# A change to a kernel

A Trainium2 kernel in raw Bass. Each change is traced through the code before it is run; then its result is given, and at the end why.

## The inputs

From the reference program:

~~~python
D_MODEL = 1024
BATCH = 1
SEQ = 1024
DEPTH = 1
CHUNK = 64
Q_BLOCK = 128
PLE_DIM = 256
D_FF = 4 * D_MODEL
EPS = 1e-6
GLA_HEADS = 4
GLA_DK = D_MODEL // 16
GLA_DV = D_MODEL // 8
GLA_GATE_RANK = 16
GLA_TAU = 16.0
GLA_WIDTH = GLA_HEADS * GLA_DV
MLA_HEADS = 8
MLA_NOPE = 64
MLA_ROPE = 32
MLA_V = 64
MLA_QK = MLA_NOPE + MLA_ROPE
MLA_Q_RANK = 256
MLA_KV_RANK = 128
MLA_WIDTH = MLA_HEADS * MLA_V
ROPE_THETA = 10000.0
D_MIX = GLA_WIDTH + MLA_WIDTH
IN_SPLITS = (GLA_HEADS * GLA_DK, GLA_HEADS * GLA_DK, GLA_WIDTH, GLA_GATE_RANK,
             GLA_WIDTH, MLA_Q_RANK, MLA_KV_RANK, MLA_ROPE)
D_IN = (GLA_HEADS * GLA_DK * 2 + GLA_WIDTH * 2 + GLA_GATE_RANK
        + MLA_Q_RANK + MLA_KV_RANK + MLA_ROPE)
POOL_WINDOWS = (2, 4, 8, 16)
N_POOL_GROUPS = len(POOL_WINDOWS)
POOL_WIDTH = D_MODEL // 2
POOL_GC = POOL_WIDTH // N_POOL_GROUPS
HEAD_DIM = 64
N_Q_HEADS = (D_MODEL // 2) // HEAD_DIM
N_KV_HEADS = 2
GROUP = N_Q_HEADS // N_KV_HEADS
WINDOW = 128
BLOCK = 128
def setup_inputs(seed=0):
    out = dict(first_inputs(seed))
    for name, value in second_inputs(seed + 1).items():
        if name != "x":
            out[name + "_2"] = value
    return out
def setup_inputs(seed=0):
    import zlib
    import numpy as np
    out = dict(_drawn_inputs(seed))
    spreads = {}
    factors = {'gla_gate_b': 2.89,
     'mla_q_norm': 6.879,
     'mla_kv_norm': 3.632,
     'qk_norm_q': 6.492,
     'qk_norm_k': 6.408,
     'ple_norm': 14.731,
     'b_ple_gate': 14.937,
     'b_in_2': 4.556,
     'attn_sinks_2': 8.0,
     'gla_gate_w2': 3.274,
     'gla_out_norm': 3.25}
    for name, (base, spread) in spreads.items():
        noise = np.random.default_rng([zlib.crc32(name.encode()), seed]).standard_normal(out[name].shape)
        drawn = base * np.exp(spread * noise) if base else spread * noise
        out[name] = __import__('jax').numpy.asarray(drawn.astype(out[name].dtype))
    for name, factor in factors.items():
        out[name] = (out[name] * factor).astype(out[name].dtype)
    return out
~~~

## The kernel

This version passes the check below. Parts that the changes do not touch are left out, as marked.

~~~python
import math
from contextlib import ExitStack
import concourse.bass as bass
import numpy as np
from concourse import mybir
F32 = mybir.dt.float32
F32R = mybir.dt.float32r
I32 = mybir.dt.int32
ACT = mybir.ActivationFunctionType
ALU = mybir.AluOpType
AX_X = mybir.AxisListType.X
P = 128
S = 1024
# ... lines 14 to 16 left out
WIN = S // P
EPS = 1e-6
CHUNK = 64
GH, GDK, GDV, GRANK = 4, 64, 128, 16
NCH = S // CHUNK
MH, NOPE, ROPE, QKD = 8, 64, 32, 96
LEVELS = [32, 16, 8, 4, 2, 1]
LAST_LEVEL = len(LEVELS) - 1
GLA_STEPS = [(0, 0), (1, 0)] + [(pr, lv) for pr in range(2) for lv in range(1, len(LEVELS))]
QBLOCKS = [(pr, qt, par) for pr in range(MH // 2) for qt in range(WIN) for par in range(2)]
# ... lines 27 to 29 left out
B_PP, B_WIN, B_WOUT, B_UP1, B_GATE, B_WIN2, B_MIXG, B_WO2 = 0, 2, 18, 26, 30, 38, 48, 72
# ... lines 31 to 94 left out
def build(nc, t):
    ctx = ExitStack()
    with ctx:
        base = (nc.sbuf_base + 31) // 32 * 32
        nc.bump_sbuf(int(207.75 * 1024) + base - nc.sbuf_base)
        def at(name, shape, kb, dt=F32):
            return nc.alloc_sbuf_tensor_at(name, shape, dt, offset=base + int(kb * 1024))
        def sem(name):
            return ctx.enter_context(nc.semaphore(name))
        XB, PB, QB_, WB, TB, RB, CB = 0, 32, 96, 160, 184, 192, 204
# ... lines 105 to 108 left out
        w_hi, w_lo = at("w_hi", [P, 2, 1024], WB + 8, F32R), at("w_lo", [P, 2, 1024], WB + 16, F32R)
# ... lines 110 to 122 left out
        Z = at("Z", [P, 16, S], QB_)
        VT = at("VT", [P, WIN, 512], XB)
        Bc, E = at("Bc", [P, 2, S], XB + 16), at("E", [P, 2, S], XB + 24)
        EX = [E, at("EX1", [P, 2, S], PB + 56)]
        KE = [at("KE0", [P, 2, S], TB), at("KE1", [P, 2, S], WB)]
        QE = [at("QE0", [P, 2, WIN, 2, CHUNK], QB_ + 40), at("QE1", [P, 2, WIN, 2, CHUNK], PB + 48)]
        reset = at("reset", [P, S], RB + 4)
        gw2 = at("gw2", [P, 256], RB + 8)
        lmask = at("lmask", [P, len(LEVELS), CHUNK], RB + 10.5, I32)
# ... lines 132 to 142 stand in the diff
        head_gate = [E[:, 0, :], E[:, 1, :], Bc[:, 0, :], Bc[:, 1, :]]
        LSQ = at("LSQ", [P, 3, S], XB)
        LRT = at("LRT", [P, 2, S], XB + 16)
        QT = at("QT", [P, MH, S], XB)
        KT = at("KT", [P, MH, S], WB)
        VA = at("VA", [P, WIN, 512], PB)
        Qtok, Ktok = at("Qtok", [P, 2, MH, QKD], PB + 32), at("Ktok", [P, 2, MH, QKD], PB + 38)
        PT = at("PT", [P, 2, WIN, 2 * P], PB + 32)
# ... lines 151 to 160 left out
        stat, rot = at("stat", [P, 92], CB + 3), at("rot", [P, 2, 2, 16], CB + 3.375)
        invf, gdiag = at("invf", [P, 16], CB + 3.625), at("gdiag", [P, 2, ROPE], RB + 9)
        dots = stat[:, 0:32]
        kr2, ksum = stat[:, 0:8], [stat[:, 8:16], stat[:, 16:24]]
# ... lines 165 to 228 left out
        ps = ctx.enter_context(nc.psum_tensor("ps", [P, 8, HALF], F32))
        def banks(a, n):
            return ps[:, a:a + n, :].rearrange("p a b -> p (a b)")
        w_landed = [sem("w_landed0"), sem("w_landed1")]
        w_hi_done, w_lo_done = sem("w_hi_done"), sem("w_lo_done")
        mm_done, evac_done = sem("mm_done"), sem("evac_done")
# ... lines 235 to 238 left out
        p_landed, cst_landed, ones_set = sem("p_landed"), sem("cst_landed"), sem("ones_set")
# ... lines 240 to 248 left out
        DOT, WIDE = 2, 1
        m = {n: sem("lat_" + n) for n in ("stat", "r", "lat", "sq", "ln")}
        g["qk"], g["diag"] = m["lat"], m["ln"]
        QK_MADE, DIAG = 4, 2
# ... lines 253 to 261 left out
        n4 = {n: sem("post_" + n) for n in ("sq", "sum", "stat", "ln", "r", "scaled", "added")}
        n5 = {n: sem("res_" + n) for n in ("hi", "ready", "sq", "sum", "stat", "ln", "r")}
        ff = {n: sem("ff_" + n) for n in ("raw0", "raw1", "sum", "hi", "lo", "mm", "first", "out", "relu", "square",
# ... lines 265 to 303 left out
        def pair_low_no(x, p, j):
            first = low_no(x, 4, 0)
            if j == 6:
                return first + 14 + 7 * p
            return first + j if p == 0 else first + 15 + 7 * (p - 1) + j
# ... lines 309 to 318 left out
        def level_bank(n):
            return (0, 3)[n] if n < 2 else 2 * ((n + 1) % 2)
        LEVEL_ORDER = (0, 1, 3, 8, 2, 4, 5, 6, 7, 9, 10, 11)
        EARLY_LEVELS = 5
# ... lines 323 to 328 stand in the diff
        def bc(ap, shape):
            return ap.to_broadcast(shape)
        class Link:
            def __init__(self, eng, steps):
                self.eng, self.steps, self.n = eng, steps, 0
            def __call__(self, ins):
                ins.then_inc(self.steps, 1)
# ... lines 336 to 359 left out
        def _(sp):
            def load(b, turn, n, slot, rows_back=0):
                if not (isinstance(b, int) and b < 2):
                    sp.wait_ge(w_lo_done, b - 1)
# ... lines 364 to 465 left out
        def _(pool):
# ... lines 467 to 471 left out
            pool.memset(ones[:, :], 1.0).then_inc(ones_set, 1)
            pool.memset(eps_c, EPS).then_inc(ones_set, 1)
            pool.memset(one_c, 1.0).then_inc(ones_set, 1)
            pool.memset(halfpi_c, math.pi / 2).then_inc(ones_set, 1)
            link(pool.memset(head_pick, 0.0))
            for par in range(2):
                link(pool.memset(head_pick[64 * par:64 * par + 64, par:par + 1], GDK ** -0.5))
            pool.sem_inc(ones_set, 2)
# ... lines 480 to 487 left out
            pool.dma_start(lmask[:, :, :], t["lmask"]).then_inc(g["consts"], 16)
            pool.wait_ge(stat_done, 1)
            link(pool.memset(reset[:, :], 1.0))
            pool.memset(reset[:, :].rearrange("p (c k) -> p c k", k=CHUNK)[:, :, 0:1], 0.0).then_inc(g["cum"], 1)
# ... lines 492 to 500 stand in the diff
            heads_of = t["w_uq"].rearrange("(h p) (k d) -> p k h d", p=P, k=2)
            for k in range(2):
                pool.dma_start(wq[:, k, :].rearrange("p (h d) -> p h d", d=QKD), heads_of[:, k]).then_inc(mha["w"], 16)
            pool.dma_start(wkv[:, 0, :].rearrange("p (h d) -> p h d", d=NOPE), t["w_uk"].rearrange("(h p) d -> p h d", p=P))\
# ... lines 505 to 507 left out
            def spill(f, slot, cols=slice(0, S)):
# ... lines 509 to 560 left out
            for n in range(DT):
                pool.wait_ge(evac_done, B_WOUT + n + 1)
# ... lines 563 to 595 left out
            pool.memset(kpad[:, 0:P], 0.0).then_inc(s["zero"], 1)
            pool.memset(vpad[:, 0, :], 0.0).then_inc(s["zero"], 1)
            pool.memset(swk[:, :], 0.0).then_inc(s["zero"], 1)
            pool.memset(swq[:, :, :], 0.0).then_inc(s["zero"], 1)
            pool.wait_ge(s["zero"], 4)
# ... lines 601 to 607 left out
            for g_ in range(16):
                pool.wait_ge(evac_done, B_MIXG + g_ + 1)
# ... lines 610 to 638 left out
        def _(act):
# ... lines 640 to 642 left out
            def w_high(b, turn, slot):
# ... lines 644 to 646 left out
                act.activation(w_hi[:, slot, :], w_stage[:, slot, :], ACT.Copy).then_inc(w_hi_done, 1)
# ... lines 648 to 653 left out
            def square(src, norm, n, waited=False):
                if not waited:
                    square_free(norm, n)
                act.activation(sqs[:, :], src, ACT.Square).then_inc(sq_done, 1)
            def one(ap, n):
                return ap[:, n:n + 1] if isinstance(n, int) else ap[:, bass.ds(n, 1)]
            def high(hi, src, cbase, n):
                settle()
                act.activation(tile(hi, n), src, ACT.Copy, scale=one(col, n + cbase)).then_inc(operand_hi, 1)
            def inverse_root(norm, users_done):
                if users_done is not None:
                    act.wait_ge(evac_done, users_done)
# ... lines 666 to 671 left out
            for k in range(2):
                act.wait_ge(p_tile_landed[k], 16)
                act.activation(p_hi[:, k, :], p_f[:, k, :], ACT.Copy).then_inc(operand_hi, 1)
            w_high(1, 0, 1)
            act.wait_ge(cst_landed, 32)
            def pp_out(n):
                act.wait_ge(pp_mm, n + 1)
                act.activation(ppout[:, n, :], banks(2 * (n % 4), 2), ACT.Copy).then_inc(pp_evac_odd, 1)
# ... lines 680 to 682 left out
            def first_square(k):
                if k >= 3:
                    act.wait_ge(ssq_done, k - 1)
                act.activation(first_sq[k % 3], X[:, k, :], ACT.Square).then_inc(sq_done, 1)
# ... lines 687 to 712 left out
            split(B_WIN + 2, 2)
            act.wait_ge(operand_ready, O_WOUT)
            act.wait_ge(evac_done, B_WIN + 3)
            for z in range(3):
                act.activation(LSQ[:, z, :], Z[:, z, :], ACT.Square).then_inc(m["sq"], 1)
            split(B_WIN + 4, 4)
            act.wait_ge(m["stat"], 2)
            for a, width in ((0, 256), (1, 128)):
                act.activation(LRT[:, a, :], banks(4 + 2 * a, 2), ACT.Ln, scale=1.0 / width, bias=eps_c).then_inc(m["ln"], 1)
# ... lines 722 to 727 left out
            split(B_WIN + 8, 4)
            next_high(B_WIN + 12, B_WIN // 2 + 6, 0)
            act.wait_ge(g["lin"], 2)
            link(act.activation(E[:, :, :], KE[0][:, :, :], ACT.Abs))
            link(act.activation(E[:, :, :], E[:, :, :], ACT.Exp, scale=-1.0))
            act.activation(E[:, :, :], E[:, :, :], ACT.Ln, bias=one_c).then_inc(g["soft"], 1)
            next_high(B_WIN + 13, B_WIN // 2 + 6, 1)
# ... lines 735 to 742 stand in the diff
            next_high(B_WIN + 14, B_WIN // 2 + 7, 0)
            act.wait_ge(g["cum"], 4)
            act.activation(decay.rearrange("p (a c) -> p a c", a=2),
                           Bc[:, :, :].rearrange("p a (c k) -> p a c k", k=CHUNK)[:, :, :, CHUNK - 1],
                           ACT.Exp, scale=1.0 / 16).then_inc(g["exps"], 1)
            act.wait_ge(g["kdec"], 1)
            act.activation(KE[0][:, :, :], KE[0][:, :, :], ACT.Exp, scale=1.0 / 16).then_inc(g["exps"], 1)
            def level(n):
                pr, lv = GLA_STEPS[n]
                act.wait_ge(g["lexp"], LEVEL_ORDER.index(n) + 1)
                e = EX[lv % 2][:, pr, :]
                if lv == LAST_LEVEL:
                    e = e.rearrange("p (n s) -> p n s", s=2)[:, :, 1]
                act.activation(e, e, ACT.Exp, scale=1.0 / 16).then_inc(g["exps"], 1)
            level(0)
            level(1)
            for j in range(4):
                act.wait_ge(g["tr"], WIN + j + 1)
                act.activation(KDT[:, 2 * j:2 * j + 2, :].rearrange("p a b -> p (a b)"), ps[:, 4 + j, :], ACT.Copy).then_inc(g["trc"], 1)
# ... lines 762 to 767 stand in the diff
                    for par in range(2):
                        i = 2 * (pr * WIN + w) + par
                        ins = act.activation(SC[:, par, pr, w, :], ident[:, :], ACT.Copy, scale=dots[:, i:i + 1])
                return ins
            def blocks_out(n):
                pr, lv = GLA_STEPS[n]
                size = LEVELS[lv]
                act.wait_ge(g["lmm"], level_mm_no(n))
                act.wait_ge(g["diag"], DIAG + 2 + pr)
                for first in range(0, P, 2 * size):
                    ins = act.activation(SC[first:first + size, :, pr, :, first + size:first + 2 * size],
# ... lines 779 to 787 stand in the diff
                level(n)
                if n == 4:
                    blocks_out(2)
                    diagonal(1, range(WIN)).then_inc(g["diag"], 1)
                    blocks_out(1)
                if n == 9:
                    blocks_out(7)
            def heads_out(pr):
                act.wait_ge(g["out"], pr + 1)
                o = banks(4, 4).rearrange("p (c b t) -> p b c t", b=2, t=CHUNK)
                for hp in range(2):
                    act.activation(head_raw[2 * pr + hp].rearrange("p (c t) -> p c t", t=CHUNK), o[:, hp], ACT.Copy).then_inc(g["oraw"], 1)
                for hp in range(2):
                    act.activation(SQG[pr][:, hp, :].rearrange("p (c t) -> p c t", t=CHUNK), o[:, hp], ACT.Square).then_inc(g["sq"], 1)
            heads_out(0)
            act.wait_ge(g["lk"], len(GLA_STEPS))
            for h in range(GH):
                act.activation(head_gate[h], Z[:, 12 + h, :], ACT.Sigmoid).then_inc(g["sig"], 1)
            act.wait_ge(g["nst"], 1)
            for h in range(2):
                act.activation(head_root[h], banks(2 * h, 2), ACT.Ln, scale=1.0 / GDV, bias=eps_c).then_inc(g["ln"], 1)
            heads_out(1)
            def roots_raw():
                act.wait_ge(g["nst"], 2)
                for h in range(2, GH):
                    act.activation(head_root[h], banks(2 * h, 2), ACT.Copy).then_inc(g["ln"], 1)
# ... lines 814 to 821 left out
            def queries_out(w):
# ... lines 823 to 825 left out
                act.activation(QT[0:QKD, :, w * P:(w + 1) * P], banks(4, 2)[0:QKD, :].rearrange("p (h t) -> p h t", t=P),
                               ACT.Copy, scale=gaincol[0:QKD, 0:1]).then_inc(mha["qe"], 1)
            def keys_out(w):
# ... lines 829 to 831 left out
                act.activation(KT[0:QKD, :, w * P:(w + 1) * P], banks(4, 2)[0:QKD, :].rearrange("p (h t) -> p h t", t=P),
                               ACT.Copy, scale=gaincol[0:QKD, 1:2]).then_inc(mha["ke"], 1)
            def tokens(w):
# ... lines 835 to 840 left out
                act.activation(SQk[:, :, :].rearrange("p h d -> p (h d)"), ps[:, 0, :], ACT.Square).then_inc(mha["sq"], 1)
                act.wait_ge(mha["made"], 3 * w + 2)
                act.activation(VA[:, w, :], ps[:, 1, :], ACT.Copy).then_inc(mha["ve"], 1)
# ... lines 844 to 852 left out
                act.activation(SQq[:, :, :].rearrange("p (b h) d -> p b (h d)", b=2), ps[:, bank:bank + 2, 0:4 * QKD], ACT.Square)\
                   .then_inc(mha["sq"], 1)
# ... lines 855 to 860 left out
            def weights_of(u):
                pr, qt, par = QBLOCKS[u]
# ... lines 863 to 883 left out
            for u, (pr, qt, par) in enumerate(QBLOCKS):
# ... lines 885 to 888 left out
                act.activation(PT[:, par, 0:n, (qt % 2) * P:(qt % 2 + 1) * P], ps[:, 4, 0:n * P].rearrange("p (k t) -> p k t", t=P),
                               ACT.Copy).then_inc(mha["ea"], 1)
                if qt >= 4:
                    n = qt - 3
                    act.wait_ge(mha["tb"], upper_groups(u + 1))
                    act.activation(PT[:, par, 4:4 + n, (qt % 2) * P:(qt % 2 + 1) * P],
                                   ps[:, 5, 0:n * P].rearrange("p (k t) -> p k t", t=P), ACT.Copy).then_inc(mha["eb"], 1)
# ... lines 896 to 901 left out
                if u in (8, 10, 12, 14):
                    k = (u - 8) // 2
                    act.wait_ge(g["fin"], k + 1)
                    act.activation(opP_hi[:, 4 + k, :], Z[:, 12 + k, :], ACT.Copy).then_inc(operand_hi, 1)
# ... lines 906 to 908 left out
            for k in range(4):
                act.wait_ge(mha["o"], 2 * k + 2)
                act.activation(opP_hi[:, k, :], Z[:, 8 + k, :], ACT.Copy).then_inc(operand_hi, 1)
            def wout_step(b, turn, n, slot):
                next_high(b, turn, slot)
                act.wait_ge(evac_done, b + 1)
# ... lines 915 to 930 left out
            def form_high(x, k):
                for hi, raw, i in ((t1_hi, t1_raw, 0), (t2_hi, t2_raw, 2)):
                    act.wait_ge(ff["sum"], sum_no(x, k, i))
                    act.activation(hi[:, k, :], raw[:, k, :], ACT.Copy).then_inc(ff["hi"], 1)
            def third_form_high(x):
                act.wait_ge(ff["sum"], sum_no(x, 3, 3))
                for k in range(4):
                    act.activation(t3_hi[:, k, :], t3_raw[:, k, :], ACT.Copy).then_inc(ff["hi"], 1)
            def last_form_high(x):
                act.wait_ge(mm_done, UP_END[x])
                for k in range(4):
                    act.activation(opQ_hi[:, k, HALF:S], X[:, k + 4, 0:HALF], ACT.Copy).then_inc(ff["hi"], 1)
            def weight_high(x, p, j):
# ... lines 944 to 956 left out
                act.activation(form_hi[j][:, :], source if j in (0, 3, 6) else source[:, :], ACT.Copy).then_inc(ff["hi"], 1)
            def pair_square(x, p, slot):
                act.wait_ge(ff["relu"], 2 * pairs_before(x, p) + slot + 1)
                act.activation(T[:, slot, :], T[:, slot, :], ACT.Square).then_inc(ff["square"], 1)
            def forms_high(x, sc, i):
# ... lines 962 to 974 left out
                act.activation(weight_form(opQ_hi, i), source, ACT.Copy).then_inc(ff["form"], 1)
# ... lines 976 to 983 left out
            def product_out(x, sc, f, dst):
                act.wait_ge(ff["mm"], step_no(x, sc, LAST_STEP[f]))
                act.activation(dst, ps[:, down_bank(sc, f):down_bank(sc, f) + 4, :], ACT.Copy).then_inc(ff["form"], 1)
# ... lines 987 to 1004 left out
            def pairs_act(x):
                for p in range(FF_PAIRS[x]):
# ... lines 1007 to 1011 left out
                    act.activation(part_1[:, :], ps[:, pair_bank(x, p, 0), :], ACT.Copy).then_inc(ff["first"], 1)
# ... lines 1013 to 1028 left out
            def end_square(h, o):
# ... lines 1030 to 1039 left out
                dst = total[:, :] if o == 0 else end_sq[(o - 1) % 4]
# ... lines 1041 to 1130 left out
            for d in range(26):
# ... lines 1132 to 1140 left out
                if d == 7:
                    for w in range(2):
# ... lines 1143 to 1145 left out
                        act.activation(vpad[:, 1 + 4 * w:5 + 4 * w, :].rearrange("p a b -> p (a b)"), ps[:, 4 + w, :], ACT.Copy)                           .then_inc(s["vtc"], 1)
# ... lines 1147 to 1155 left out
            def merged_high(n):
                act.wait_ge(s["mrg"], n + 1)
                act.activation(opQ_hi[:, n, :], X[:, n, :], ACT.Copy).then_inc(operand_hi, 1)
# ... lines 1159 to 1169 left out
            def half_root(norm, turn, bank, dst):
                act.wait_ge(norm["stat"], turn + 1)
                act.activation(dst, ps[:, bank, :], ACT.Ln, scale=1.0 / D, bias=eps_c).then_inc(norm["ln"], 1)
                act.wait_ge(norm["ln"], turn + 1)
                act.activation(dst, dst, ACT.Exp, scale=-0.5).then_inc(norm["r"], 1)
            def mix_square(half, n):
                if n >= 2:
                    act.wait_ge(n4["sum"], half * DT + n)
                elif half and n == 0:
                    act.wait_ge(n4["stat"], 1)
                act.activation((mix_sq if n else mix_sum)[:, :], X[:, n, cols_of(half)], ACT.Square).then_inc(n4["sq"], 1)
            def res_high(half, k):
# ... lines 1182 to 1187 left out
                elif half and k == 0:
                    act.wait_ge(n5["stat"], 1)
                act.activation((res_sq if k else res_sum)[:, :], X[:, k, cols_of(half)], ACT.Square).then_inc(n5["sq"], 1)
            for n in range(DT):
                next_high(B_WO2 + n, (B_WO2 + n) // 2, n % 2)
                act.wait_ge(evac_done, B_WO2 + n + 1)
                mix_square(0, n)
            for n in range(DT):
# ... lines 1196 to 1198 left out
                act.wait_ge(evac_done, B_WO2B + n + 1)
# ... lines 1200 to 1202 left out
            for n in range(DT):
# ... lines 1204 to 1211 left out
                act.wait_ge(evac_done, B_UPA + n + 1)
                act.activation(T[:, n % 2, 0:HALF], T[:, n % 2, 0:HALF], ACT.Square).then_inc(ff["square"], 1)
            for n in range(DT):
# ... lines 1215 to 1230 left out
                act.wait_ge(evac_done, B_UPB + n + 1)
                act.activation(T[:, n % 2, HALF:S], T[:, n % 2, HALF:S], ACT.Square).then_inc(ff["square"], 1)
# ... lines 1233 to 1236 left out
            def end_gain(h, o):
                a, m = o // 4, o % 4
                n = 2 * m + a
                act.wait_ge((n5, n4)[h]["sq"], 16 + o + 1)
                act.activation(X[:, n, cols_of(h)], X[:, n, cols_of(h)], ACT.Copy, scale=col[:, C_MLPPOST + n:C_MLPPOST + n + 1])                   .then_inc(n5["hi"], 1)
# ... lines 1242 to 1256 left out
        def _(v):
            link = Link(v, dve_step)
            def w_low(b, turn, slot):
                v.wait_ge(w_hi_done, b + 1)
                v.tensor_tensor(w_lo[:, slot, :], w_stage[:, slot, :], w_hi[:, slot, :].bitcast(F32), ALU.subtract)\
                 .then_inc(w_lo_done, 1)
# ... lines 1263 to 1266 left out
            def low(hi, lo, src, count, n, cbase=None):
                v.wait_ge(operand_hi, n + (count + 1))
                h = tile(hi, n).bitcast(F32)
                if cbase is None:
                    ins = v.tensor_tensor(tile(lo, n), src, h, ALU.subtract)
                else:
                    ins = v.scalar_tensor_tensor(tile(lo, n), src, one(col, n + cbase), h, ALU.mult, ALU.subtract)
                ins.then_inc(operand_ready, 1)
# ... lines 1275 to 1288 left out
            def pp_out(n):
                v.wait_ge(pp_mm, n + 1)
                v.tensor_copy(ppout[:, n, :], banks(2 * (n % 4), 2)).then_inc(pp_evac, 1)
# ... lines 1292 to 1308 left out
            v.sem_inc(evac_done, 2)
# ... lines 1310 to 1321 left out
            def win_step(b, turn, n, slot, split_next=True):
# ... lines 1323 to 1325 left out
                v.tensor_tensor(tile(Z, n), banks(2 * slot, 2), R[:, :], ALU.mult).then_inc(evac_done, 1)
            normed(v, B_WIN, 4, win_step)
            v.wait_ge(m["sq"], 2)
# ... lines 1329 to 1348 left out
            v.wait_ge(evac_done, B_WIN + 3)
            for z in range(3):
                v.scalar_tensor_tensor(Z[:, z, :], Z[:, z, :], col[:, C_QN + z:C_QN + z + 1], LRT[:, z // 2, :],
                                       ALU.mult, ALU.mult).then_inc(m["lat"], 1)
            v.wait_ge(pp_spilled, 16)
            stream(v, B_WIN + 8, 4, win_step, 8)
            v.wait_ge(g["logit"], 2)
            v.wait_ge(mha["sin"], 2)
            for pr in range(2):
                v.tensor_scalar(KE[0][:, pr, :], banks(4 + 2 * pr, 2), col[:, C_GATEB + pr:C_GATEB + pr + 1], None,
# ... lines 1359 to 1367 stand in the diff
            v.wait_ge(g["lin"], 2)
            link(v.scalar_tensor_tensor(kef, kef, 0.0, E[:, :, :].rearrange("p a b -> p (a b)"), ALU.min, ALU.subtract))
            v.wait_ge(m["lat"], 4)
            v.wait_ge(g["cum"], 1)
            for pr in range(2):
                v.tensor_tensor_scan(Bc[:, pr, :], reset[:, :], KE[0][:, pr, :], 0.0, ALU.mult, ALU.add).then_inc(g["cum"], 1)
            v.wait_ge(g["cum"], 3)
            v.sem_inc(g["cum"], 1)
            q_t, k_t = Z[:, 4:6, :], Z[:, 6:8, :]
            def chunked(ap):
                return ap.rearrange("p a (c k) -> p (a c) k", k=CHUNK)
            def exponents(n):
                pr, lv = GLA_STEPS[n]
                size = LEVELS[lv]
                nodes = S // (2 * size)
                Bn = Bc[:, pr, :].rearrange("p (n s l) -> p n s l", s=2, l=size)
                En = EX[lv % 2][:, pr, :].rearrange("p (n s l) -> p n s l", s=2, l=size)
                mid = bc(Bn[:, :, 0, size - 1:size], [P, nodes, size])
                if lv >= 2:
                    v.wait_ge(g["lk"], earlier(n, 2) + 1)
                ins = v.tensor_tensor(En[:, :, 1, :], Bn[:, :, 1, :], mid, ALU.subtract)
                if lv < LAST_LEVEL:
                    ins = v.tensor_tensor(En[:, :, 0, :], mid, Bn[:, :, 0, :], ALU.subtract)
                ins.then_inc(g["lexp"], 1)
            def factors(n):
                pr, lv = GLA_STEPS[n]
                size = LEVELS[lv]
                v.wait_ge(g["exps"], level_exp_no(n))
# ... lines 1396 to 1418 stand in the diff
            exponents(0)
            exponents(1)
            next_low(B_WIN + 14, None, 0)
            v.wait_ge(g["exps"], 2)
            v.tensor_tensor(KE[0][:, :, :], k_t, KE[0][:, :, :], ALU.mult).then_inc(g["kdec"], 1)
            win_step(B_WIN + 14, None, 14, 0, False)
            factors(0)
# ... lines 1426 to 1440 stand in the diff
                    v.wait_ge(g["states"], 2 + pr * 15 + c if c else 2)
                    bank = 4 + 2 * (c % 2) + (c // 2) // 4
                    u = ps[:, bank, ((c // 2) % 4) * P:((c // 2) % 4 + 1) * P]
                    v.scalar_tensor_tensor(ST8[:, pr, c + 1, :], ST8[:, pr, c, :], decay[:, pr * NCH + c:pr * NCH + c + 1],
                                           u, ALU.mult, ALU.add).then_inc(g["states"], 1)
            def merge(n):
                pr, lv = GLA_STEPS[n]
                size = LEVELS[lv]
                v.wait_ge(g["lmm"], level_mm_no(n))
                if lv == 2:
                    v.wait_ge(g["wide"], WIDE + 2 + 2 * pr)
                else:
# ... lines 1453 to 1459 stand in the diff
            exponents(2)
            factors(2)
            exponents(4)
            v.wait_ge(g["consts"], 16)
            for pr in range(2):
                v.memset(ST8[:, pr, 0, :], 0.0).then_inc(g["states"], 1)
# ... lines 1466 to 1479 left out
            for h in range(GH):
                gr = Z[:, 12 + h, :]
# ... lines 1482 to 1513 left out
            v.sem_inc(mha["tab"], 1)
# ... lines 1515 to 1525 left out
            def tokens(w):
                s2 = w % 2
                v.wait_ge(mha["sq"], 2 * w + 1)
# ... lines 1529 to 1540 left out
                v.wait_ge(mha["sq"], 2 * w + 2)
# ... lines 1542 to 1546 left out
                halves = [P, 2, 4, 16]
                if w:
                    v.wait_ge(mha["tok"], 4 * w)
                for dst, tab, flip in ((rot1, cosq, 0), (rot2, sinq, 1)):
                    for j in range(2):
                        v.tensor_tensor(dst[:, j].rearrange("p (b h) f -> p b h f", b=2), x[j ^ flip],
                                        bc(tab[:, w, j].unsqueeze(1).unsqueeze(1), halves), ALU.mult).then_inc(mha["rot"], 1)
# ... lines 1554 to 1565 left out
            def maximum(u):
                pr, qt, par = QBLOCKS[u]
# ... lines 1568 to 1575 left out
            def normalise(u):
                pr, qt, par = QBLOCKS[u]
# ... lines 1578 to 1609 left out
            def wout_step(b, turn, n, slot):
# ... lines 1611 to 1613 left out
                v.tensor_tensor(tile(X, n), tile(X, n), banks(2 * slot, 2), ALU.add).then_inc(evac_done, 1)
                v.wait_ge(evac_done, b + 1)
# ... lines 1616 to 1949 left out
            def pooled(gi):
# ... lines 1951 to 1953 left out
                src, step, slot = u, 1, 0
                while step < width:
                    dst = pool_t[:, slot, :]
# ... lines 1957 to 1959 left out
                    src, step, slot = dst, step * 2, 1 - slot
# ... lines 1961 to 2019 left out
            for d in range(26):
# ... lines 2021 to 2033 left out
                if d < 10:
                    v.tensor_tensor(Z2[:, QKV_FIRST[d], :], banks(2 * slot, 2), R[:, :], ALU.mult).then_inc(evac_done, 1)
                else:
                    if d >= 12:
                        v.wait_ge(kept[d % 2], 16 * ((d - 10) // 2))
                    v.tensor_tensor(T[:, d % 2, :], banks(2 * slot, 2), R[:, :], ALU.mult).then_inc(evac_done, 1)
# ... lines 2040 to 2048 left out
            for n in range(DT):
# ... lines 2050 to 2058 left out
                v.sem_inc(evac_done, 1)
# ... lines 2060 to 2064 left out
            def mix_in(b, half, n):
                next_low(b, None, n % 2)
                v.wait_ge(mm_done, b + 1)
                v.tensor_copy(X[:, n, cols_of(half)], ps[:, 2 * (n % 2) + half, :]).then_inc(evac_done, 1)
                if n:
                    v.wait_ge(n4["sq"], half * DT + n + 1)
                    v.wait_ge(n4["sum"], half * DT + n)
                    v.tensor_tensor(mix_sum[:, :], mix_sum[:, :], mix_sq[:, :], ALU.add).then_inc(n4["sum"], 1)
                else:
                    v.sem_inc(n4["sum"], 1)
            def scale_mix(half, k):
                if k == 0:
                    v.wait_ge(n4["r"], half + 1)
                v.wait_ge(evac_done, B_WO2 + half * DT + k + 1)
# ... lines 2079 to 2084 left out
            def res_low(half, k):
# ... lines 2086 to 2090 left out
                if k:
                    v.wait_ge(n5["sq"], half * DT + k + 1)
                    v.wait_ge(n5["sum"], half * DT + k)
                    v.tensor_tensor(res_sum[:, :], res_sum[:, :], res_sq[:, :], ALU.add).then_inc(n5["sum"], 1)
                else:
                    v.sem_inc(n5["sum"], 1)
# ... lines 2097 to 2103 left out
            for n in range(DT):
# ... lines 2105 to 2113 left out
                v.scalar_tensor_tensor(T[:, n % 2, 0:HALF], ps[:, 2 * (n % 2), :], 0.0, end_r[0], ALU.max, ALU.mult).then_inc(evac_done, 1)
                if n:
                    res_low(1, n - 1)
            for n in range(DT):
# ... lines 2118 to 2132 left out
                v.scalar_tensor_tensor(T[:, n % 2, HALF:S], ps[:, 2 * (n % 2) + 1, :], 0.0, end_r[1], ALU.max, ALU.mult)\
                 .then_inc(evac_done, 1)
# ... lines 2135 to 2162 left out
        def _(pe):
# ... lines 2164 to 2177 left out
            def dense(hi, lo, ready, ks=range(DT)):
                def body(b, turn, n, slot, split_next=True):
                    pe.wait_ge(w_lo_done, b + 1)
                    pe.wait_ge(evac_done, b - 1)
# ... lines 2182 to 2196 left out
            for b in range(2):
                pe.wait_ge(w_lo_done, b + 1)
# ... lines 2199 to 2207 left out
                pe.sem_inc(mm_done, 1)
            pe.wait_ge(pp_evac, 3)
            pe.wait_ge(pp_evac_odd, 3)
            pe.wait_ge(ones_set, 4)
# ... lines 2212 to 2216 left out
            w_in(B_WIN + 1, None, 1, 1)
            stream(pe, B_WIN, 4, w_in, 0, 1)
            w_in(B_WIN + 4, None, None, 0)
            pe.wait_ge(r_done, 1)
            pe.wait_ge(m["sq"], 3)
            pe.wait_ge(m["lat"], 1)
            for a in range(2):
# ... lines 2224 to 2226 left out
                mm.then_inc(m["stat"], 1)
            w_in(B_WIN + 5, None, None, 1)
            stream(pe, B_WIN + 4, 4, w_in, 0, 1)
            pe.wait_ge(m["ln"], 2)
            pe.wait_ge(g["w2"], 16)
            for pr in range(2):
                for half in range(2):
                    mm = pe.matmul(ps[:, 4 + 2 * pr + half, :], gw2[0:GRANK, pr * P:(pr + 1) * P],
                                   Z[0:GRANK, 3, half * HALF:(half + 1) * HALF], start=True, stop=True)
                mm.then_inc(g["logit"], 1)
# ... lines 2237 to 2249 stand in the diff
                for f in range(4):
                    mm = pe.transpose(ps[:, VT_BANKS[w % 3], f * P:(f + 1) * P], Z[:, 8 + f, w * P:(w + 1) * P], ident[:, :])
                mm.then_inc(g["tr"], 1)
                if w == 0:
                    pe.wait_ge(mha["ang"], 2)
                    for x in range(WIN):
                        mm = pe.transpose(ps[:, 6, x * ROPE:(x + 1) * ROPE], Z[64:96, 3, x * P:(x + 1) * P], ident[64:96, 64:96])
                    mm = pe.matmul(ps[:, 6, 256:320], ones[:, :], gdiag[:, :, :].rearrange("p a b -> p (a b)"), start=True, stop=True)
                    mm.then_inc(mha["krt"], 1)
            pe.wait_ge(mha["krc"], 2)
# ... lines 2260 to 2266 stand in the diff
                                      KE[0][:, pr, w * P:(w + 1) * P], ident[:, :])
                if w % 2:
                    mm.then_inc(g["tr"], 1)
            w_in(B_WIN + 15, None, 15, 1)
            def level_scores(n):
                pr, lv = GLA_STEPS[n]
                pe.wait_ge(g["lk"], n + 1)
                if n == 3:
                    pe.wait_ge(g["wide"], WIDE + 1)
                elif n in (4, 9):
                    pe.wait_ge(g["wide"], WIDE + (3 if n == 4 else 4))
# ... lines 2278 to 2285 stand in the diff
                size = LEVELS[lv]
                pe.wait_ge(g["lk"], n + 1)
                if n == 7:
                    pe.wait_ge(g["lcp"], merge_no(5))
                for w in range(WIN):
                    for node in range(P // (2 * size)):
                        first, out = 2 * size * node, 2 * size * w
                        mm = pe.matmul(ps[first:first + size, level_bank(n), out:out + 2 * size],
                                       KE[lv % 2][:, pr, w * P + first:w * P + first + size],
                                       QE[lv % 2][:, pr, w, :, size * node:size * node + size], start=True, stop=True)
                mm.then_inc(g["lmm"], 1)
            def updates(pr):
                for c in range(NCH):
                    toks = slice(64 * (c % 2), 64 * (c % 2) + 64)
                    bank = 4 + 2 * (c % 2) + (c // 2) // 4
                    for hp in range(2):
                        h = 2 * pr + hp
                        mm = pe.matmul(ps[64 * hp:64 * hp + 64, bank, ((c // 2) % 4) * P:((c // 2) % 4 + 1) * P],
                                       KDT[toks, c // 2, h * 64:(h + 1) * 64], VT[toks, c // 2, h * P:(h + 1) * P],
# ... lines 2305 to 2312 stand in the diff
                    for par in range(2):
                        h = 2 * pr + par
                        mm = pe.matmul(both[:, par], VT[:, w, h * P:(h + 1) * P],
                                       SC[:, par, pr, w, :].rearrange("p (x t) -> p x t", x=2), start=False, stop=(w % 2 == 1 and par == 1))
                return mm
            def squares(pr):
                pe.wait_ge(g["sq"], 2 * pr + 2)
                for hp in range(2):
                    for half in range(2):
                        mm = pe.matmul(ps[:, 4 * pr + 2 * hp + half, :], ones[:, :], SQG[pr][:, hp, half * HALF:(half + 1) * HALF],
                                       start=True, stop=True)
# ... lines 2324 to 2329 stand in the diff
            block_scores(1)
            block_scores(2)
            level_scores(3)
            pe.wait_ge(g["states"], 2 + 15)
# ... lines 2334 to 2336 left out
            pe.wait_ge(g["qx"], 1)
            inter_output(0, range(0, 8))
            level_scores(5)
            inter_output(0, range(8, NCH))
# ... lines 2341 to 2348 left out
            pe.wait_ge(g["sq"], 2)
            pe.wait_ge(g["qx"], 2)
            inter_output(1, range(NCH))
# ... lines 2352 to 2392 left out
            def scores_of(u):
                pr, qt, par = QBLOCKS[u]
# ... lines 2395 to 2405 left out
            def turn_weights(u):
                pr, qt, par = QBLOCKS[u]
# ... lines 2408 to 2444 left out
            def pairs_pe(x):
                for p in range(FF_PAIRS[x]):
                    for j, (hi, lo, k0, c0) in enumerate(pair_forms):
                        if p == 0 and j == 4:
                            pe.wait_ge(evac_done, UP_END[x])
# ... lines 2450 to 2452 left out
                        elif j == 1 and p:
                            pe.wait_ge(ff["first"], pairs_before(x, p))
# ... lines 2455 to 2463 left out
            def down_pe(x):
                last = FF_PAIRS[x] - 1
                for sc in range(2):
                    plain = x == 1 and sc == 0
                    for i in range(STEPS):
                        f, g = form_of(i)
                        if i == FIRST_STEP[f]:
                            if sc == 0 and f < 2:
                                pe.wait_ge(ff["out"], out_no(x, last, (5, 7)[f]))
                                pe.wait_ge(ff["first"], pairs_before(x, last) + 1)
# ... lines 2474 to 2499 left out
            def half_statistic(norm, turn, bank, total):
                pe.wait_ge(norm["sum"], turn * DT + DT)
                pe.matmul(ps[:, bank, :], ones[:, :], total[:, :], start=True, stop=True).then_inc(norm["stat"], 1)
# ... lines 2503 to 2505 left out
            def gate_part(b, odd):
                if not odd:
                    pe.wait_ge(w_lo_done, b + 1)
# ... lines 2509 to 2520 left out
            def mixed_block(b, slot, between):
                pe.wait_ge(w_lo_done, b + 1)
                pe.wait_ge(evac_done, b - 1)
# ... lines 2524 to 2526 left out
            def scores2(u):
                n, grp = u // 2, u % 2
                r = slice(64 * grp, 64 * grp + 64)
                if u == 0:
                    pe.wait_ge(s["rope"], 2)
                    pe.wait_ge(s["vtc"], 2)
                    pe.wait_ge(s["zero"], 2)
# ... lines 2534 to 2540 left out
                mm.then_inc(s["qk"], 1)
# ... lines 2542 to 2670 left out
    for lv, size in enumerate(LEVELS):
# ... lines 2672 to 2708 left out
~~~

## The check

Each version is built for the chip and then run in the instruction-level simulator with its race detector on. The run must end, and the outputs must be finite and agree with the reference within bounds. A version can fail by a data race, a semaphore race, a deadlock, NaN or inf, wrong values, a read of memory that it has not written, or a refusal by the build. The simulator fills memory that was never written with NaN and refuses most reads of bytes that still belong to an earlier tile.

## Change 1, to the kernel above

~~~diff
--- before.py
+++ after.py
@@ -132,11 +132,11 @@
         SC = at("SC", [P, 2, 2, WIN, P], PB)
         ST8 = at("ST8", [P, 2, NCH, P], PB + 16)
         KDT = at("KDT", [P, WIN, 256], QB_ + 32)
-        QX = at("QX", [P, 2, NCH, 2, CHUNK], PB + 32)
+        QX = at("QX", [P, 2, NCH, CHUNK], PB + 32)
         EB = at("EB", [P, 2, S], WB + 8)
         SQG = [at("SQG0", [P, 2, S], WB + 16), at("SQG1", [P, 2, S], WB + 8)]
         decay = small[:, 8:40]
-        QK = at("QK", [P, 2, S], XB)
+        QK = at("QK", [P, 2, S], WB)
         head_pick = small[:, 3:5]
         head_root = [at(f"head_root{h}", [P, S], PB + 16 + 4 * h)[:, :] for h in range(GH)]
         head_raw = [Z[:, n, :] for n in (4, 6, 5, 7)]
@@ -323,6 +323,8 @@
         def level_exp_no(n):
             i = LEVEL_ORDER.index(n)
             return i + 3 if i < EARLY_LEVELS else i + 4
+        def right_queries(lv, pr):
+            return QE[lv % 2][:, pr, 0:4, :, :].rearrange("p w b t -> p (w b t)")
         def earlier(n, back):
             pr, lv = GLA_STEPS[n]
             return GLA_STEPS.index((pr, lv - back))
@@ -492,9 +494,8 @@
             pool.wait_ge(g["tr"], WIN)
             pool.memset(QE[0][:, :, :, :, :], 0.0).then_inc(g["zero"], 1)
             pool.wait_ge(mm_done, B_WOUT)
-            pool.memset(QX[:, 0, :, :, :], 0.0).then_inc(g["zero"], 1)
-            pool.memset(QE[1][:, :, :, :, :], 0.0).then_inc(g["zero"], 1)
-            pool.memset(QX[:, 1, :, :, :], 0.0).then_inc(g["zero"], 1)
+            for pr in range(2):
+                pool.memset(QE[1][:, pr, :, :, :], 0.0).then_inc(g["zero"], 1)
             pool.wait_ge(evac_done, B_WOUT)
             pool.wait_ge(g["cum"], 4)
             pool.wait_ge(mha["krc"], 1)
@@ -735,8 +736,6 @@
             act.wait_ge(mha["krt"], 1)
             act.activation(krt[:, :, :, :].rearrange("p a b c -> p (a b c)"), ps[:, 6, 0:256], ACT.Copy).then_inc(mha["krc"], 1)
             act.activation(rot[:, :, :, :].rearrange("p a b c -> p (a b c)"), ps[:, 6, 256:320], ACT.Copy).then_inc(mha["krc"], 1)
-            act.wait_ge(g["dot"], DOT + 1)
-            act.activation(dots, ps[:, 6, 320:352], ACT.Copy).then_inc(g["diag"], 1)
             for w in range(WIN):
                 act.wait_ge(g["tr"], w + 1)
                 act.activation(VT[:, w, :], ps[:, VT_BANKS[w % 3], :], ACT.Copy).then_inc(g["trc"], 1)
@@ -762,6 +761,9 @@
             level(3)
             level(8)
             act.wait_ge(mm_done, B_WOUT)
+            level(2)
+            act.wait_ge(g["dot"], DOT + 1)
+            act.activation(dots, ps[:, 1, 0:32], ACT.Copy).then_inc(g["diag"], 1)
             act.wait_ge(g["diag"], DIAG + 1)
             def diagonal(pr, windows):
                 for w in windows:
@@ -779,9 +781,7 @@
                                          ps[first:first + size, level_bank(n), 0:16 * size].rearrange("p (w b l) -> p b w l", b=2, l=size),
                                          ACT.Copy)
                 ins.then_inc(g["wide"], 1)
-            diagonal(0, range(0, 4))
-            level(2)
-            diagonal(0, range(4, WIN)).then_inc(g["diag"], 1)
+            diagonal(0, range(WIN)).then_inc(g["diag"], 1)
             blocks_out(0)
             act.activation(EB[:, :, :], Bc[:, :, :], ACT.Exp, scale=1.0 / 16).then_inc(g["exps"], 1)
             for n in LEVEL_ORDER[EARLY_LEVELS:]:
@@ -1359,9 +1359,6 @@
                                 ALU.add).then_inc(g["lin"], 1)
             win_step(B_WIN + 12, None, 12, 0)
             next_low(B_WIN + 13, B_WIN // 2 + 6, 1)
-            v.wait_ge(evac_done, B_WIN + 8)
-            v.wait_ge(m["stat"], 2)
-            v.tensor_tensor(QK[:, :, :], Z[:, 4:6, :], Z[:, 6:8, :], ALU.mult).then_inc(g["qk"], 1)
             win_step(B_WIN + 13, None, 13, 1, False)
             v.wait_ge(g["soft"], 1)
             kef = KE[0][:, :, :].rearrange("p a b -> p (a b)")
@@ -1396,23 +1393,27 @@
                 if n == 0:
                     v.wait_ge(g["zero"], 1)
                     v.wait_ge(g["tr"], WIN + 4)
-                elif n == 2:
-                    v.wait_ge(g["zero"], 3)
+                elif lv == 1:
+                    v.wait_ge(g["zero"], 2 + pr)
+                    v.wait_ge(g["dot"], DOT + 1)
                 if lv >= 2:
                     v.wait_ge(g["lmm"], level_mm_no(earlier(n, 2)))
-                for par in range(2):
-                    r = slice(64 * par, 64 * par + 64)
-                    dst = QE[lv % 2][r, pr, :, par, :].rearrange("p x (n l) -> p x n l", l=size)
-                    qh = q_t[r, pr, :].rearrange("p (x n s l) -> p x n s l", x=WIN, s=2, l=size)
-                    eh = EX[lv % 2][r, pr, :].rearrange("p (x n s l) -> p x n s l", x=WIN, s=2, l=size)
-                    ins = v.scalar_tensor_tensor(dst, qh[:, :, :, 1, :], GDK ** -0.5, eh[:, :, :, 1, :], ALU.mult, ALU.mult)
+                    halves = lambda ap: ap.rearrange("p (n s l) -> p n s l", s=2, l=size)[:, :, 1, :]
+                    v.scalar_tensor_tensor(right_queries(lv, pr).rearrange("p (n l) -> p n l", l=size), halves(q_t[:, pr, :]), GDK ** -0.5,
+                                           halves(EX[lv % 2][:, pr, :]), ALU.mult, ALU.mult)
+                    if lv == LAST_LEVEL:
+                        v.sem_inc(g["lk"], 1)
+                else:
+                    for par in range(2):
+                        r = slice(64 * par, 64 * par + 64)
+                        dst = QE[lv][r, pr, :, par, :].rearrange("p x (n l) -> p x n l", l=size)
+                        qh = q_t[r, pr, :].rearrange("p (x n s l) -> p x n s l", x=WIN, s=2, l=size)
+                        eh = EX[lv][r, pr, :].rearrange("p (x n s l) -> p x n s l", x=WIN, s=2, l=size)
+                        v.scalar_tensor_tensor(dst, qh[:, :, :, 1, :], GDK ** -0.5, eh[:, :, :, 1, :], ALU.mult, ALU.mult)
                 left = lambda ap: ap.rearrange("p (n s l) -> p n s l", s=2, l=size)[:, :, 0, :]
                 key, kx, ex = KE[lv % 2][:, pr, :], k_t[:, pr, :], EX[lv % 2][:, pr, :]
-                if lv == 1:
-                    ins = v.tensor_tensor(key, kx, ex, ALU.mult)
-                elif lv < LAST_LEVEL:
-                    ins = v.tensor_tensor(left(key), left(kx), left(ex), ALU.mult)
-                ins.then_inc(g["lk"], 1)
+                if lv < LAST_LEVEL:
+                    v.tensor_tensor(left(key), left(kx), left(ex), ALU.mult).then_inc(g["lk"], 1)
             Bf = chunked(Bc[:, :, :])
             v.tensor_tensor(chunked(KE[0][:, :, :]), bc(Bf[:, :, CHUNK - 1:CHUNK], [P, 2 * NCH, CHUNK]), Bf, ALU.subtract)\
              .then_inc(g["kdec"], 1)
@@ -1426,15 +1427,13 @@
             factors(1)
             exponents(3)
             exponents(8)
+            v.wait_ge(w_lo_done, B_WIN + 16)
+            v.tensor_tensor(QK[:, :, :], q_t, k_t, ALU.mult).then_inc(g["qk"], 1)
             win_step(B_WIN + 15, None, 15, 1, False)
             def inter_queries(pr):
                 v.wait_ge(g["exps"], EARLY_LEVELS + 3)
-                v.wait_ge(g["zero"], 2 + 2 * pr)
-                for par in range(2):
-                    r = slice(64 * par, 64 * par + 64)
-                    ins = v.scalar_tensor_tensor(QX[r, pr, :, par, :], q_t[r, pr, :].rearrange("p (c t) -> p c t", t=CHUNK), GDK ** -0.5,
-                                                 EB[r, pr, :].rearrange("p (c t) -> p c t", t=CHUNK), ALU.mult, ALU.mult)
-                ins.then_inc(g["qx"], 1)
+                v.scalar_tensor_tensor(QX[:, pr, :, :].rearrange("p c t -> p (c t)"), q_t[:, pr, :], GDK ** -0.5, EB[:, pr, :],
+                                       ALU.mult, ALU.mult).then_inc(g["qx"], 1)
             def states(pr):
                 v.wait_ge(g["upd"], pr + 1)
                 for c in range(NCH - 1):
@@ -1453,7 +1452,7 @@
                     v.wait_ge(g["lcp"], merge_no(earlier(n, 1)))
                 right = SC[:, :, pr, :, :].rearrange("p b w (n s l) -> p b w n s l", s=2, l=size)[:, :, :, :, 1, :]
                 msk = lmask[:, lv, :].rearrange("p (n l) -> p n l", l=size)
-                src = banks(level_bank(n), 2).rearrange("p (w b n l) -> p b w n l", w=WIN, b=2, l=size)
+                src = banks(level_bank(n), 2).rearrange("p (b w n l) -> p b w n l", w=WIN, b=2, l=size)
                 for par in range(2):
                     ins = v.copy_predicated(right[:, par], bc(msk.unsqueeze(1), [P, WIN, CHUNK // size, size]), src[:, par])
                 ins.then_inc(g["lcp"], 1)
@@ -2237,13 +2236,6 @@
             stream(pe, B_WIN + 8, 6, w_in)
             pe.wait_ge(g["lin"], 2)
             pe.wait_ge(evac_done, B_WIN + 12)
-            pe.wait_ge(g["qk"], QK_MADE + 1)
-            pe.wait_ge(ones_set, 6)
-            for pr in range(2):
-                for w in range(WIN):
-                    i = 2 * (pr * WIN + w)
-                    mm = pe.matmul(ps[:, 6, 320 + i:322 + i], QK[:, pr, w * P:(w + 1) * P], head_pick, start=True, stop=True)
-            mm.then_inc(g["dot"], 1)
             for w in range(WIN):
                 if w >= 3:
                     pe.wait_ge(g["trc"], w - 2)
@@ -2260,7 +2252,6 @@
             w_in(B_WIN + 14, None, 14, 0)
             pe.wait_ge(g["kdec"], 2)
             pe.wait_ge(g["trc"], WIN)
-            pe.wait_ge(g["diag"], DIAG + 1)
             for w in range(WIN):
                 for pr in range(2):
                     mm = pe.transpose(ps[:, 4 + w // 2, (2 * (w % 2) + pr) * P:(2 * (w % 2) + pr + 1) * P],
@@ -2278,8 +2269,11 @@
                 else:
                     pe.wait_ge(g["lcp"], merge_no(n - 2))
                 for w in range(WIN):
-                    key = k_t[:, pr, w * P:(w + 1) * P] if lv == LAST_LEVEL else KE[lv % 2][:, pr, w * P:(w + 1) * P]
-                    mm = pe.matmul(banks(level_bank(n), 2)[:, w * P:(w + 1) * P], key, QE[lv % 2][:, pr, w, :, :], start=True, stop=True)
+                    for par in range(2):
+                        r = slice(64 * par, 64 * par + 64)
+                        key = k_t[r, pr, w * P:(w + 1) * P] if lv == LAST_LEVEL else KE[lv % 2][r, pr, w * P:(w + 1) * P]
+                        mm = pe.matmul(ps[:, level_bank(n) + par, w * CHUNK:(w + 1) * CHUNK], key,
+                                       right_queries(lv, pr)[r, w * CHUNK:(w + 1) * CHUNK], start=True, stop=True)
                 mm.then_inc(g["lmm"], 1)
             def block_scores(n):
                 pr, lv = GLA_STEPS[n]
@@ -2305,8 +2299,12 @@
                                        start=True, stop=True)
                 mm.then_inc(g["upd"], 1)
             def inter_output(pr, chunks):
-                for c in chunks:
-                    pe.matmul(banks(4, 4)[:, c * P:(c + 1) * P], ST8[:, pr, c, :], QX[:, pr, c, :, :], start=(c % 4 == 0), stop=False)
+                for par in range(2):
+                    r = slice(64 * par, 64 * par + 64)
+                    for c in chunks:
+                        first = c * P + par * CHUNK
+                        pe.matmul(banks(4, 4)[:, first:first + CHUNK], ST8[r, pr, c, :], QX[r, pr, c, :],
+                                  start=(par == 0 and c % 4 == 0), stop=False)
             def intra_output(pr, windows):
                 for w in windows:
                     both = banks(4, 4)[:, 2 * w * P:(2 * w + 2) * P].rearrange("p (x b t) -> p b x t", x=2, b=2)
@@ -2324,6 +2322,14 @@
                 mm.then_inc(g["nst"], 1)
             q_t, k_t = Z[:, 4:6, :], Z[:, 6:8, :]
             pe.wait_ge(g["trc"], WIN + 4)
+            pe.wait_ge(g["qk"], QK_MADE + 1)
+            pe.wait_ge(ones_set, 6)
+            pe.wait_ge(evac_done, B_WIN + 15)
+            for pr in range(2):
+                for w in range(WIN):
+                    i = 2 * (pr * WIN + w)
+                    mm = pe.matmul(ps[:, 1, i:i + 2], QK[:, pr, w * P:(w + 1) * P], head_pick, start=True, stop=True)
+            mm.then_inc(g["dot"], 1)
             block_scores(0)
             updates(0)
             pe.wait_ge(evac_done, B_WOUT)
~~~

### Trace

1. The diff, hunk by hunk.
 - Buffers: `QX` loses its head axis, so 16 KiB becomes 8 KiB at PB+32. `QK` moves from XB to WB, the bytes of `KE[1]`.
 - `right_queries`: a packed 512-column view of `QE[lv % 2][:, pr]`.
 - Pool: the `QX` memsets go and the `QE[1]` memset is split by `pr`; `g["zero"]` totals 3.
 - Act: the dots copy now reads bank 1 and comes after `level(2)`, which moves before the diagonals.
 - Vector: `QK` is made after `exponents(8)`. `factors` packs queries for lv >= 2, writes only left keys at lv 1, and signals the last level by `v.sem_inc(g["lk"], 1)`. `inter_queries` becomes one instruction. The `merge` source is head-major.
 - PE: dots go to bank 1 before `block_scores(0)`; the `diag` wait before the KDT transposes is removed. `level_scores` and `inter_output` use 64-row operands.

2. Is `QK` safe at WB? `v.wait_ge(w_lo_done, B_WIN + 16)` asks for 18. The waits of `mix_in` suggest `next_low(b)` splits block b+1, so `next_low(B_WIN + 14)` gives 18 earlier on the same queue. `w_low` itself waited on `w_hi_done`, so both readers of the staging area are done. The first `KE[1]` write is `factors(2)`, behind `v.wait_ge(g["dot"], DOT + 1)`, after PE has read `QK`. The WOUT load gate is left out; `KE[1]` occupies the same bytes in the earlier version.

3. Is the `qk` count right? `g["qk"] = m["lat"]`. PE waits for `lat` 1 before the statistic, then three z products add 3, giving 4 = `QK_MADE`. The new product makes 5, as PE expects. The `lat` 4 wait before the scans does not need `QK`. `Z[4:8]` is complete because the later w_low on the same FIFO has signalled. Closed.

4. VT overwrites XB without the dot wait. LSQ lies there (12 KiB). PE's `stat` followed its `lat` 1 wait, and act waited `m["stat"]` 2 before LRT. VT writes also wait on `tr`. The LSQ readers are finished.

5. Bank 1. Block 14 uses banks 0 and 1, and PE waits `evac_done` B_WIN+15 = 17, its evacuation. `block_scores(0)` uses bank 0, (1) bank 3, (2) bank 2, and `updates` banks 4 to 7, so act's dots read meets no write in bank 1. `level_scores(3)` writes banks 0 and 1 after `wide` WIDE+1, from `blocks_out(0)`, which act issues after the dots copy. The removed KDT `diag` wait protected only dots in bank 6; the krt reads there are covered by `krc` 2.

6. Deadlock? Act `level(2)` needs `lexp` 5; the exponents order is 0, 1, 3, 8, 2, and vector reaches `exponents(2)` after block 15 without needing dots. PE needs `qk`, made before `win_step(15)`. `factors(2)` needs exps 7, zero 2, dot 3; act gives exps 7 before waiting for dot. `exponents(3)` and `exponents(8)` need `lk` 1 and 2, from `factors(0)` and `factors(1)`. Diag runs 2, 3 (dots), 4 (diagonal 0), as `blocks_out(0)` asks. No cycle.

7. QX without the pool memset: what orders its first write after the operands formerly in PB? `inter_queries` waits exps 8: decay 1, KE0 2, levels 0, 1, 3, 8, 2 give 3 to 7, EB 8. Act passed `mm_done` B_WOUT before that. Every QX byte is written by the full-width instruction. Closed. The zero waits 2+pr reach 2 and 3, as the pool supplies.

8. Packed queries: 4·2·64 = 512 columns = S/2. Window w has 64 right queries at w·64, which PE reads as `w * CHUNK`. Head par goes to bank `level_bank(n)+par`, 8·64 = 512 columns, and `(b w n l)` matches. The interleaved row tiles write different banks, as the Trainium skill's PSUM page demands.

9. KE[1] right halves: at lv 3, column 20 is written neither by lv 1 (20 mod 32 >= 16) nor by lv 3 (20 mod 8 = 4). `QK` wrote that byte, finite, and PE waited on it. The score rows of right keys go through `lmask`, so the finite leftover should not be selected.

10. `inter_output`: with chunks 0..7, par 0 ends in bank 5 and par 1 begins in bank 4, so neighbouring row tiles differ in bank. `start` at c%4 == 0, par 0 clears each bank once; the remaining disjoint columns overwrite, and later intra products accumulate. The PSUM page's zero-region rule agrees. Columns c·128 + par·64 keep the old order.

11. The `lk` signal. For lv < 5 the key product carries `.then_inc(g["lk"], 1)`, a completion signal behind the query product. For lv 5 (n = 6 and 11) the code is `v.scalar_tensor_tensor(right_queries...)` with no increment, then `v.sem_inc(g["lk"], 1)`. Does that increment wait for the product? The Trainium skill's PSUM page says sequencer-only semaphore operations wait for earlier instructions to be dispatched, not completed, and tells authors to put the increment on the producing instruction or on a drain. Elsewhere this kernel precedes a publishing increment with a wait: `v.wait_ge(g["cum"], 3)` then `v.sem_inc(g["cum"], 1)`. No wait stands here.

12. The consumer: `level_scores(6)` does `pe.wait_ge(g["lk"], 7)` and reads `right_queries(5, 0)` for par 0 and 1. The product covers 512 elements per partition, so `lk` can reach 7 while it runs. Could another wait cover it? PE also waits `merge_no(4)`. That orders the product only if vector issues `factors(6)` before `merge(4)`; those calls are left out. `merge(4)` waits only for `lmm` of n = 4, so it does not itself depend on `factors(6)`. The same holds for n = 11 with `merge(9)`. The QE[1] write and PE's read have no printed completion edge.

13. Weighing. Layout, counts, banks and the QK placement close. The last-level `sem_inc` is the one place where a producer lost its completion increment, and its printed signal leaves the QE[1] write unordered with the PE read. The forecast is a data race at n = 6; it would be averted only if the omitted merge order happens to cover it.

Verdict before the run: it fails with a data race (chance of passing: 36 in 100).

### Result

The version read memory that it had not written, or went out of bounds.

~~~text
RuntimeError: Attempt to read data for sbuf tensor KE1_75 (id: 32) accessed memory that's potentially conflicting with
  - QK_88 (line 101, 
~~~

## Trying a fix

The message, cut after "line 101", says a read through `KE1` meets bytes still owned by `QK`. `QK` fills all 2 x 1024 columns at WB, but `factors` at lv 1 now writes only left halves (column mod 32 below 16), and lv 3 only columns with mod 8 below 4. Column 20 stays `QK`'s. `level_scores(4)` is the first reader of whole 128-column windows of `KE[1]`. Step 9 called that leftover finite and masked; the mask acts after the refused read. The line that dropped the full lv 1 key product set it off. Restoring that product claims every column for both pairs, already behind the dot wait; `KE[0]` already has a full product. Separately, step 11's bare `sem_inc` signals dispatch only, so its increment moves onto the last-level query product.

~~~diff
--- before.py
+++ after.py
@@ -1400,8 +1400,8 @@
                     v.wait_ge(g["lmm"], level_mm_no(earlier(n, 2)))
                     halves = lambda ap: ap.rearrange("p (n s l) -> p n s l", s=2, l=size)[:, :, 1, :]
-                    v.scalar_tensor_tensor(right_queries(lv, pr).rearrange("p (n l) -> p n l", l=size), halves(q_t[:, pr, :]), GDK ** -0.5,
-                                           halves(EX[lv % 2][:, pr, :]), ALU.mult, ALU.mult)
+                    ins = v.scalar_tensor_tensor(right_queries(lv, pr).rearrange("p (n l) -> p n l", l=size), halves(q_t[:, pr, :]), GDK ** -0.5,
+                                                 halves(EX[lv % 2][:, pr, :]), ALU.mult, ALU.mult)
                     if lv == LAST_LEVEL:
-                        v.sem_inc(g["lk"], 1)
+                        ins.then_inc(g["lk"], 1)
                 else:
                     for par in range(2):
@@ -1413,5 +1413,7 @@
                 left = lambda ap: ap.rearrange("p (n s l) -> p n s l", s=2, l=size)[:, :, 0, :]
                 key, kx, ex = KE[lv % 2][:, pr, :], k_t[:, pr, :], EX[lv % 2][:, pr, :]
-                if lv < LAST_LEVEL:
+                if lv == 1:
+                    v.tensor_tensor(key, kx, ex, ALU.mult).then_inc(g["lk"], 1)
+                elif lv < LAST_LEVEL:
                     v.tensor_tensor(left(key), left(kx), left(ex), ALU.mult).then_inc(g["lk"], 1)
             Bf = chunked(Bc[:, :, :])
~~~

The lv 1 product writes all 1024 columns of each pair before any whole-window read, and its inputs are complete because `exponents` fills both halves below the last level. Each call of `factors` still adds one to `lk`, so no count or space total moves. The last-level queries now signal on completion. What remains is a fault the early stop hid, such as a value error in the packed scores or the two row tiles; their layout and bank arithmetic agree. Chance of passing: 83 in 100.

The patched version failed with a data race.

~~~text
PsumBankConflict: PSUM bank conflict (core 0): PE WRITE(ps) and the earlier PE WRITE(ps) both use PSUM bank 4, partitions 0-31, and nothing orders them: the earlier instruction is PE instruction #1111 and engine PE is only synchronized with PE instructions through #1091. PSUM collision: two Tensor Engine matmuls from different row tiles (stationary operands at SBUF partitions 0 and 64, tiling mode 64x128) write the same PSUM bank quadrant (partitions 0-127 and 0-127) without ordering. The PE array runs different row tiles of one tiling mode concurrently; on trn2 this is NRT error 1004 (PSUM_COLLISION) at 4 or more fp32 columns per matmul and silently wrong sums at 1-2 columns. Order the two with a semaphore wait, or put them on different banks. (neuron-cc's scheduler fences such pairs, in a pass concourse does not run; Tile serializes the accesses to each PSUM bank.)
[cut]
~~~

### A second try, on top of the first

The `KE1` message is gone; a second fault that it hid now shows. Two matmuls with stationary operands at partitions 0 and 64, each writing all 128 partitions of bank 4, are unordered. In `inter_output`, par 0 takes `ST8[0:64]` and par 1 `ST8[64:128]`; chunks 0 to 3 of both go to bank 4, 4 to 7 to bank 5. Step 10 compared only neighbours, but PE is synchronized only through #1091, the earlier write is #1111, and queue order does not order row tiles. Both heads must share a bank for the later sums, so a completion wait is needed. The last par 0 matmul now increments `g["dot"]`, which PE alone likely raises and which stands at `DOT + 1`; three calls add one each. `level_scores` and `updates` keep their row tiles on different banks.

~~~diff
--- before.py
+++ after.py
@@ -2304,8 +2304,12 @@
                 for par in range(2):
                     r = slice(64 * par, 64 * par + 64)
+                    if par:
+                        pe.wait_ge(g["dot"], DOT + 2 + 2 * pr + chunks[0] // 8)
                     for c in chunks:
                         first = c * P + par * CHUNK
-                        pe.matmul(banks(4, 4)[:, first:first + CHUNK], ST8[r, pr, c, :], QX[r, pr, c, :],
-                                  start=(par == 0 and c % 4 == 0), stop=False)
+                        mm = pe.matmul(banks(4, 4)[:, first:first + CHUNK], ST8[r, pr, c, :], QX[r, pr, c, :],
+                                       start=(par == 0 and c % 4 == 0), stop=False)
+                    if par == 0:
+                        mm.then_inc(g["dot"], 1)
             def intra_output(pr, windows):
                 for w in windows:
~~~

The three calls raise `dot` to 4, 5 and 6, and PE waits for exactly those counts, so each par 1 write follows every par 0 write of its call. Vector's later wait for 3 at lv 1 stays safe: PE waited on `lk` 3, which followed count 3, before adding more. The full-height matmuls afterwards use another tiling mode. The risk is a left-out later use of that semaphore, or wrong values that both faults hid. Chance of passing: 74 in 100.

The patched version passed the check.

The run confirms the two repairs together, though not on a chip; the `sem_inc` hunk was never tested alone. The full lv 1 key product only restores ownership, and gives up the left-only write there. The `dot` wait cures the row-tile race; it ends the overlap of the two heads' passes, across banks too. That PE alone raises `dot`, and that `level_scores(4)` reads first, are guesses at left-out lines. The first try was wrong that the bank arithmetic of the row tiles agrees: in `inter_output` both tiles write the same banks. The second try was wrong that both heads must share a bank: the message offers different banks as the other cure, though the layout that `intra_output` and `heads_out` use would then have to change as well.

## Why change 1 failed

The rule that decides the first fault is the check's own sentence: most reads of bytes that still belong to an earlier tile are refused. Before the change the full lv 1 key product protected these lines. On a chip the leftover is written, finite and ordered before PE's read by `pe.wait_ge(g["qk"], QK_MADE + 1)`. A stale key affects only its own output row, which `copy_predicated` was already meant to discard, since lv 3 read lv 1 keys there before the change. Only the checker objects.

The second fault is one a chip can meet. The Trainium skill's PSUM page says that different row tiles must not write one bank at the same time, and that software has to synchronise them. Before the change `inter_output` contracted all 128 rows of `ST8[:, pr, c, :]`, so there was only one row tile.

The trace in hindsight. Step 9 found the exact column, then closed it with "finite" and "should not be selected". It tested values and order, not ownership. Step 2 likewise cleared WB by timing alone, and step 13's claim that the `QK` placement closes repeats the error. The check's sentence, set beside the lost full lv 1 write, showed the refusal before the run.

Step 8 had the row-tile rule and used it rightly for `level_scores`. Step 10 then asked only whether neighbouring matmuls differ in bank. The rule concerns all matmuls of both passes that nothing orders, so the wait between the passes could be seen to be missing. Step 13's claim that the banks close repeats this error.

Steps 11 to 13 ranked the bare `v.sem_inc(g["lk"], 1)` first. The Trainium skill's PSUM page supports the concern: a sequencer increment is not a completion signal. The patched version does not have it. Whether the checker would have reported it was not run. Its consumer is `level_scores(6)`, while the refused read is likely at n = 4, so the ranking was wrong even if that fault is real. Step 12 also misread `merge(4)`: besides `lmm` it waits for `lcp` of `merge(3)`, which adds no printed wait on `factors(6)`.

To carry over. When a change places a new buffer on another's bytes and also narrows the other's writes, list every column the later full-width read takes and who last wrote it under that name. Under this check, most reads of finite, ordered and masked leftovers of another allocation are still refused. When a change splits a contraction into row tiles, list every bank quadrant that both tiles write and find the wait between the writes, or give the tiles different banks; queue order is not such a wait.
